# A change to a kernel

A Trainium2 kernel in raw Bass. Each change is traced through the code before it is run; then its result is given, and at the end why.

## The inputs

From the reference program:

~~~python
D_MODEL = 1024
BATCH = 1
SEQ = 512
DEPTH = 1
DEC_BATCH = 8
DEC_SEQ = 16
PAST_LEN = 256
CHUNK = 64
Q_BLOCK = 128
N_HEADS = 8
QK_HEAD_DIM = 64
V_HEAD_DIM = 2 * QK_HEAD_DIM
ATTN_WIDTH = N_HEADS * V_HEAD_DIM
D_RNN = 1024
N_RNN_BLOCKS = 8
RNN_BLOCK = D_RNN // N_RNN_BLOCKS
CONV_WIDTH = 4
RG_C = 8.0
N_GROUPS = 4
EXPERTS_PER_GROUP = 4
N_EXPERTS = N_GROUPS * EXPERTS_PER_GROUP
TOP_K_IN_GROUP = 2
D_EXPERT = 512
N_BRANCHES = 2
EPS = 1e-6
Q_COLS = N_HEADS * 2 * QK_HEAD_DIM
K_COLS = N_HEADS * 2 * QK_HEAD_DIM
V_COLS = ATTN_WIDTH
IN_WIDTH = Q_COLS + K_COLS + V_COLS + 2 * D_RNN + N_BRANCHES * D_MODEL
kernel_name = 'hybrid_diffattn_rglru_hmoe_stream_step'
~~~

The reference program's inputs, by name, type and shape:

~~~text
x_prompt: float32 [1, 512, 1024]
x_sample: float32 [8, 16, 1024]
cache_k: float32 [1, 8, 256, 8, 2, 64]
cache_v: float32 [1, 8, 256, 8, 128]
state_conv: float32 [1, 8, 3, 1024]
state_rnn: float32 [1, 8, 1024]
norm1_g: float32 [1, 1024]
w_in: float32 [1, 1024, 7168]
lambda_q1: float32 [1, 64]
lambda_k1: float32 [1, 64]
lambda_q2: float32 [1, 64]
lambda_k2: float32 [1, 64]
subln_g: float32 [1, 128]
w_attn_proj: float32 [1, 1024, 1024]
conv_w: float32 [1, 4, 1024]
conv_b: float32 [1, 1024]
w_rg_a: float32 [1, 8, 128, 128]
b_rg_a: float32 [1, 1024]
w_rg_i: float32 [1, 8, 128, 128]
b_rg_i: float32 [1, 1024]
rg_lambda: float32 [1, 1024]
w_rnn_proj: float32 [1, 1024, 1024]
b_gate: float32 [1, 2048]
w_out: float32 [1, 1024, 1024]
norm2_g: float32 [1, 1024]
w_group: float32 [1, 1024, 4]
b_group: float32 [1, 4]
w_router: float32 [1, 1024, 16]
b_router: float32 [1, 16]
w1: float32 [1, 16, 1024, 512]
w3: float32 [1, 16, 1024, 512]
w2: float32 [1, 16, 512, 1024]
final_norm_g: float32 [1024]
~~~

## The kernel

This version passes the check below. Parts that the changes do not touch are left out, as marked.

~~~python
from contextlib import ExitStack
import numpy as np
import concourse.bass as bass
from concourse import mybir
F32 = mybir.dt.float32
I32 = mybir.dt.int32
ACT = mybir.ActivationFunctionType
ALU = mybir.AluOpType
AX = mybir.AxisListType
P = 128
D = 1024
KT = D // P
SEQ, NS, DS, PAST = 512, 8, 16, 256
NQ = SEQ // P
TOK = SEQ + NS * DS
TT = TOK // P
# ... lines 17 to 20 left out
NE = NG * EG
FE = 512
# ... lines 23 to 28 left out
NSEL = 2 * TOK
OVMAX = (NSEL - NE) // P
NBLK = NE + OVMAX
CREDIT = 1
# ... lines 33 to 37 left out
K_ID, K_ONE, K_TRI, K_SEL, K_M0, K_M1, K_MASKQ, K_MASKV, K_IND, K_MST, K_EID, K_BLK, K_TOK = (
    0, 128, 256, 384, 448, 449, 450, 578, 642, 898, 1026, 1042, 1051)
NK = K_TOK + TT
# ... lines 41 to 61 left out
class Chain:
    def __init__(self, eng, sem, start=0):
        self.eng, self.sem, self.base, self.n = eng, sem, start, 0
    def at(self, base):
        self.base, self.n = base, 0
    def __call__(self, ins):
        self.n += 1
        ins.then_inc(self.sem, 1)
        self.eng.wait_ge(self.sem, self.base + self.n)
def build(nc, A, O):
    top = ExitStack()
    with top:
        def sb(name, shape, dt=F32, ctx=top):
            return ctx.enter_context(nc.sbuf_tensor(name, shape, dt))
        def sem(name):
            return top.enter_context(nc.semaphore(name))
        bank = [top.enter_context(nc.psum_tensor(f"bank{i}", [P, 512], F32)) for i in range(8)]
        cst = sb("cst", [P, NK])
        ident = cst[:, K_ID:K_ID + P]
# ... lines 81 to 86 left out
        eps_t = sb("eps_t", [P, 1])
        xn2_d = nc.dram_tensor("xn2_scratch", (TOK, D), F32, kind="Internal").ap()
        idx_d = nc.dram_tensor("block_tokens", (NBLK * P, 1), I32, kind="Internal").ap()
        y_d = nc.dram_tensor("block_outputs", (NBLK * P, D), F32, kind="Internal").ap()
# ... lines 91 to 115 left out
        with nc.Block() as block:
            @block.sync
            def _(sp_):
                sp_.dma_start(cst[:, :], A["shape_constants"]).then_inc(cst_in, 16)
# ... lines 120 to 129 left out
                for i, n in enumerate(("lambda_q1", "lambda_k1", "lambda_q2", "lambda_k2")):
                    sp_.dma_start(lvec[:, i, :], A[n].to_broadcast([P, DH])).then_inc(lam_in, 16)
                sp_.dma_start(subln[:, :], A["subln_g"].rearrange("l d -> d l")).then_inc(lam_in, 16)
                sp_.wait_ge(zidx_set, 1)
                sp_.dma_start(idx_d.rearrange("(b p) o -> b (p o)", p=P), zidx[:, :]).then_inc(idx_zeroed, 16)
                sp_.wait_ge(idx_zeroed, 16)
            @block.gpsimd
            def _(pool):
# ... lines 138 to 140 left out
                for b in range(NE, NBLK):
                    pool.dma_start(y_d[b * P:(b + 1) * P, :], zero[:, :]).then_inc(y_zeroed, 16)
                pool.wait_ge(y_zeroed, 16 * OVMAX)
            @block.scalar
            def _(act):
# ... lines 146 to 151 left out
                nc.scalar.activation(ss1[:, 1, :], ss1[:, 0, :], ACT.Sqrt, scale=1.0 / D,
                                     bias=eps_t[:, 0:1]).then_inc(roots1, 1)
# ... lines 154 to 158 left out
            def _(dve):
                chain = Chain(dve, dve1)
                nc.vector.memset(eps_t[:, :], EPS).then_inc(eps_set, 1)
# ... lines 162 to 288 left out
        def wait_unit(eng, h, name):
            eng.wait_ge(pr_done, h * NU + (UNITS.index(name) + 1))
        with nc.Block() as block:
            @block.sync
            def _(sp_):
# ... lines 294 to 307 left out
                def store_kv(h, par):
                    sp_.wait_ge(pr_dve, CREDIT + h * len(ON_DVE) + TT)
                    for j, n in enumerate(("k", "v")):
# ... lines 311 to 315 left out
                        sp_.dma_start(outp[:, :, bass.ds(h * P, P)], kvt[par][:, 0:NQ, j, :]).then_inc(kv_stored[par], 16)
                        sp_.dma_start(outs[:, bass.ds(h * P, P)], kvt[par][:, NQ, j, :]).then_inc(kv_stored[par], 16)
# ... lines 318 to 342 left out
            def _(pe):
# ... lines 344 to 396 left out
                with pe.Fori(0, H // 2) as i:
                    for par in range(2):
                        h = i * 2 + par
                        pe.wait_ge(w_in[par], i * 80 + 80)
                        for t in range(TT):
                            ring_wait(h, par, f"kv{t}")
                            for k in range(KT):
                                mm = nc.tensor.matmul(unit_bank(f"kv{t}")[:, 0:2 * P], xnT[:, k, t * P:(t + 1) * P],
                                                      wb[par][:, k, 1:3, :], start=(k == 0), stop=(k == KT - 1))
# ... lines 406 to 408 left out
                        for n, ts in enumerate(((0, 1), (2, 3), (4,))):
                            ring_wait(h, par, f"kT{n}")
                            pe.wait_ge(pr_dve, CREDIT + h * len(ON_DVE) + (ts[-1] + 1))
                            for t in ts:
                                mm = nc.tensor.transpose(unit_bank(f"kT{n}")[:, (t % 2) * P:(t % 2 + 1) * P],
                                                         kvt[par][:, t, 0, :], ident)
                            mm.then_inc(pr_done, 1)
                        pe.wait_ge(kc_in, h * 16 + 16)
                        for u in range(4):
                            turn_wait(h, par, u)
                            for n in range(4):
                                mm = nc.tensor.transpose(tbank(par, u)[:, n * P:(n + 1) * P],
                                                         kc[:, 4 * u + n, :], ident)
# ... lines 422 to 424 left out
                        for g in range(2):
# ... lines 426 to 428 left out
                            nc.tensor.matmul(bank[3 + g][:, KNEW:SKEYS], cst[0:NS, K_IND + g * P:K_IND + (g + 1) * P],
                                             cst[0:NS, K_MST:K_MST + P], start=False, stop=True)
# ... lines 431 to 476 left out
            def _(act):
                def softmax_exp(h, u, n):
                    act.wait_ge(max_ready, h * 5 + (u + 1))
                    for m in range(2):
                        ins = nc.scalar.activation(ebuf[u % 2][:, m, 0:n], bank[3 + m][:, 0:n], ACT.Exp,
                                                   bias=stat[:, u, 2 + m:3 + m], scale=SCALE,
                                                   accum_out=stat[:, u, 4 + m:5 + m])
                    ins.then_inc(exp_done, 1)
                def turned(h, par, u, out, n):
                    act.wait_ge(pt_done, h * NT + (u + 1))
                    nc.scalar.activation(out, bank[5 + (par * NT + u) % 2][:, 0:n], ACT.Copy).then_inc(pt_out, 1)
                act.wait_ge(init2, 3)
                with act.Fori(0, H // 2) as i:
                    for par in range(2):
                        h = i * 2 + par
                        wait_unit(act, h, "q0")
                        nc.scalar.activation(qT[:, 0:HALF], unit_bank("q0")[:, 0:HALF], ACT.Copy).then_inc(pr_act, 1)
                        wait_unit(act, h, "q1")
                        qs = unit_bank("q1")[:, SEQ - HALF:HALF].rearrange("p (b q) -> p b q", q=DS)
                        for m in range(2):
                            rows = slice(m * DH, (m + 1) * DH)
                            nc.scalar.activation(qbd[rows, :, m, :], qs[rows], ACT.Copy)
                        nc.scalar.activation(qT[:, HALF:TOK], unit_bank("q1")[:, 0:HALF], ACT.Copy).then_inc(pr_act, 1)
                        for n, (c0, c1) in enumerate(((0, 256), (256, 512), (512, 640))):
                            wait_unit(act, h, f"kT{n}")
                            nc.scalar.activation(kT[:, c0:c1], unit_bank(f"kT{n}")[:, 0:c1 - c0], ACT.Copy) \
# ... lines 503 to 511 left out
                        nc.scalar.activation(gr[:, 0:HALF], unit_bank("gr0")[:, 0:HALF], ACT.Copy).then_inc(pr_act, 1)
# ... lines 513 to 515 left out
                        nc.scalar.activation(gr[:, HALF:TOK], unit_bank("gr1")[:, 0:HALF], ACT.Copy).then_inc(pr_act, 1)
# ... lines 517 to 519 left out
                        for name, out, c in (("ra0", thr, R_BA), ("ra1", thr, R_BA), ("ri0", thi, R_BI)):
                            wait_unit(act, h, name)
                            s = slice(HALF * int(name[2]), HALF * int(name[2]) + HALF)
                            nc.scalar.activation(out[:, s], unit_bank(name)[:, 0:HALF], ACT.Tanh,
                                                 bias=hcol[par][:, c:c + 1], scale=0.5).then_inc(pr_act, 1)
# ... lines 525 to 527 left out
                        nc.scalar.activation(thi[:, HALF:TOK], unit_bank("ri1")[:, 0:HALF], ACT.Tanh,
                                             bias=hcol[par][:, R_BI:R_BI + 1], scale=0.5).then_inc(pr_act, 1)
                        turned(h, par, 8, wT[1][:, 0:4 * P], 4 * P)
                        act.wait_ge(pr_act, CREDIT + h * len(ON_ACT) + len(ON_ACT))
                        nc.scalar.activation(ra[:, :], thr[:, :], ACT.Tanh, bias=hcol[par][:, C_SP2:C_SP2 + 1],
                                             scale=hcol[par][:, C_SP2:C_SP2 + 1]).then_inc(decay, 1)
                        act.wait_ge(gcube, h + 1)
                        nc.scalar.activation(gw[:, :], gw[:, :], ACT.Tanh, scale=GELU_C).then_inc(gtanh, 1)
# ... lines 536 to 538 left out
                        nc.scalar.activation(oms[:, NQ:2 * NQ], oms[:, 0:NQ], ACT.Sqrt, scale=1.0 / DV,
                                             bias=eps_t[:, 0:1]).then_inc(roots2, 1)
            @block.vector
            def _(dve):
                chain = Chain(dve, dve2)
                def row_max(h, u, n):
                    for m in range(2):
                        ins = nc.vector.tensor_reduce(stat[:, u, m:m + 1], bank[3 + m][:, 0:n], AX.X, ALU.max)
# ... lines 547 to 559 left out
                with dve.Fori(0, H // 2) as i:
                    for par in range(2):
# ... lines 562 to 582 left out
                        for g in range(2):
                            ins = nc.vector.tensor_scalar(selc[:, g, :], cst[:, K_SEL:K_SEL + 64],
# ... lines 585 to 602 left out
                        nc.vector.tensor_scalar(stc[:, bass.ds(h, 1), 0:3], xpad[:, SEQ:SEQ + 3]
                                                .rearrange("p (o c) -> p o c", o=1), 1.0, None, ALU.mult)
                        nc.vector.tensor_scalar(stc[:, bass.ds(h, 1), 3:27].rearrange("p o (b w) -> p (o b) w", w=3),
                                                spad[:, :, DS:DS + 3], 1.0, None, ALU.mult)
                        dve.wait_ge(os_done, h + 1)
                        nc.vector.tensor_scalar(oTs[:, bass.ds(h, 1), :], bank[7][:, 0:P]
# ... lines 609 to 626 left out
                        ins = nc.vector.tensor_tensor(oraw[:, :, :], bank[7][:, :].rearrange("p (t c) -> p t c", c=DV),
                                                      stat[:, 1:5, 6:7].to_broadcast([P, NQ, DV]), ALU.mult)
# ... lines 629 to 631 left out
                        nc.vector.tensor_reduce(oms[:, 0:NQ], osq[:, :, :], AX.X, ALU.add).then_inc(ms_ready, 1)
# ... lines 633 to 646 left out
                        nc.vector.tensor_scalar(stc[:, bass.ds(h, 1), 27:28], rh[:, SEQ - 1:SEQ]
                                                .rearrange("p (o c) -> p o c", o=1), 1.0, None, ALU.mult)
                        nc.vector.tensor_scalar(
                            stc[:, bass.ds(h, 1), 28:36],
# ... lines 651 to 654 left out
                        nc.vector.scalar_tensor_tensor(
                            yT[:, bass.ds(h, 1), :], rh[:, :].rearrange("p (o c) -> p o c", o=1), 0.5,
# ... lines 657 to 659 left out
                        nc.vector.tensor_tensor(
                            on[:, bass.ds(h, 1), :, :].rearrange("p o t c -> p (o t) c"), oraw[:, :, :],
                            oms[:, 2 * NQ:3 * NQ].rearrange("p (t o) -> p t o", o=1).to_broadcast([P, NQ, DV]),
# ... lines 663 to 665 left out
            def _(pool):
                for s in (pr_act, pr_dve, pt_out, exp_done, op_out, rnn_done, *kv_stored):
                    pool.sem_inc(s, CREDIT)
# ... lines 669 to 674 left out
def build_rest(nc, A, O, v):
    top, mid, bank, cst, ident, ones = (v[n] for n in ("top", "mid", "bank", "cst", "ident", "ones"))
    sb, sem, eps_t, pcol, subln = (v[n] for n in ("sb", "sem", "eps_t", "pcol", "subln"))
    xnT, yT, on, oTs, stc = (v[n] for n in ("xnT", "yT", "on", "oTs", "stc"))
    xn2_d, idx_d, y_d, xp, xs = (v[n] for n in ("xn2_d", "idx_d", "y_d", "xp", "xs"))
    def sbr(name, shape, ctx, dt=F32):
        return ctx.enter_context(nc.sbuf_tensor(name, shape, dt, side="right"))
    x2 = sbr("x2", [P, TT, D], top)
    late = ExitStack()
    mT = sbr("mT", [P, KT, TOK], late)
    wo = sbr("wo", [P, KT, D], late)
    st3 = ExitStack()
    attnT = sb("attnT", [P, KT, TOK], ctx=st3)
    wm = [sb(f"wm{i}", [P, KT, 4, P], ctx=st3) for i in range(2)]
# ... lines 689 to 692 left out
    srow2 = sb("srow2", [P, D], ctx=st3)
# ... lines 694 to 702 left out
    gate0 = 5 * D
    with nc.Block() as block:
        @block.sync
        def _(sp_):
            def load(n, par):
                for j, src in enumerate((w_cols[:, :, bass.ds(gate0 + n * P, P)],
                                         A["w_attn_proj"][0].rearrange("(k p) n -> p k n", p=P)[:, :, bass.ds(n * P, P)],
                                         w_cols[:, :, bass.ds(gate0 + D + n * P, P)],
                                         A["w_rnn_proj"][0].rearrange("(k p) n -> p k n", p=P)[:, :, bass.ds(n * P, P)])):
                    sp_.dma_start(wm[par][:, :, j, :], src).then_inc(wm_in[par], 16)
                sp_.dma_start(gcol[par][:, :], pcol[:, bass.ds(n, 1), R_GA:R_GR + 1]
# ... lines 714 to 719 left out
            with sp_.Fori(0, KT // 2 - 1) as i:
# ... lines 721 to 725 left out
            for dst, r0, r1 in ((O["new_conv_prompt"][0, 0], 0, 3),
                                (O["new_conv_sample"][0].rearrange("b w d -> (b w) d"), 3, 27),
                                (O["new_rnn_prompt"][0], 27, 28), (O["new_rnn_sample"][0], 28, 36)):
                sp_.dma_start(dst, srow2[r0:r1, :]).then_inc(st_stored, 16)
            sp_.wait_ge(st_stored, 64)
        @block.tensor
        def _(pe):
# ... lines 733 to 736 left out
            for g in range(2):
                for k in range(4):
                    mm = nc.tensor.transpose(bank[2 + g][:, k * P:(k + 1) * P], stc[:, 4 * g + k, :], ident)
                mm.then_inc(oms_done, 1)
            for h in range(H):
# ... lines 742 to 745 left out
                for t in range(NQ):
                    mm = nc.tensor.transpose(bank[4 + h % 4][:, t * P:(t + 1) * P], on[:, h, t, :], ident)
# ... lines 748 to 751 left out
            with pe.Fori(0, KT // 2) as i:
                for par in range(2):
                    n = i * 2 + par
                    pe.wait_ge(wm_in[par], i * 80 + 80)
                    for j, kind in enumerate(KINDS):
# ... lines 757 to 761 left out
                        for half in range(2):
                            for k in range(KT):
                                mm = nc.tensor.matmul(bank[2 * j + half][:, 0:HALF], wm[par][:, k, j, :],
                                                      src[:, k, half * HALF:(half + 1) * HALF],
                                                      start=(k == 0), stop=(k == KT - 1))
                            mm.then_inc(mg_done, 1)
        @block.gpsimd
        def _(pool):
            for s in (mg_act, mg_dve, merged):
                pool.sem_inc(s, CREDIT)
        @block.scalar
        def _(act):
            for g in range(2):
                act.wait_ge(oms_done, g + 1)
                nc.scalar.activation(tg[:, g, 0:512], bank[g][:, :], ACT.Sqrt, scale=1.0 / DV,
                                     bias=eps_t[:, 0:1]).then_inc(oroot, 1)
            for h in range(H):
# ... lines 779 to 781 left out
                nc.scalar.activation(attnT[:, h, 0:SEQ], bank[4 + h % 4][:, :], ACT.Copy,
                                     scale=subln[:, 0:1]).then_inc(at_out, 1)
            act.wait_ge(os_norm, 2)
            with act.Fori(0, KT // 2) as i:
                for par in range(2):
# ... lines 787 to 789 left out
                    for j, kind in enumerate(KINDS):
                        for half in range(2):
# ... lines 792 to 794 left out
                            nc.scalar.activation(tg[:, j // 2, half * HALF:(half + 1) * HALF],
                                                 bank[2 * j + half][:, 0:HALF], ACT.Tanh,
                                                 bias=gcol[par][:, j // 2:j // 2 + 1], scale=0.5).then_inc(mg_act, 1)
        @block.vector
        def _(dve):
# ... lines 800 to 812 left out
            with dve.Fori(0, KT // 2) as i:
                for par in range(2):
                    n = i * 2 + par
                    for j, kind in enumerate(KINDS):
                        if kind[0] == "g":
                            continue
                        dst = m1 if kind[0] == "a" else m2
                        for half in range(2):
                            s = slice(half * HALF, (half + 1) * HALF)
                            dve.wait_ge(mg_done, n * NM + (2 * j + half + 1))
                            dve.wait_ge(mg_act, CREDIT + n * 4 + (2 * (j // 2) + half + 1))
                            nc.vector.scalar_tensor_tensor(dst[:, s], tg[:, j // 2, s], 1.0,
                                                           bank[2 * j + half][:, 0:HALF], ALU.add, ALU.mult) \
                                .then_inc(mg_dve, 1)
                    dve.wait_ge(mg_dve, CREDIT + n * 4 + 4)
                    nc.vector.tensor_tensor(mT[:, bass.ds(n, 1), :], m1[:, :].rearrange("p (o c) -> p o c", o=1),
                                            m2[:, :].rearrange("p (o c) -> p o c", o=1), ALU.add).then_inc(merged, 1)
    st3.close()
    mid.close()
    w13 = [sb(f"w13_{i}", [P, 2, KT, FE]) for i in range(2)]
# ... lines 833 to 839 stand in the diff
    w3s = A["w3"][0].rearrange("e (k p) f -> e p k f", p=P)
    w2s = A["w2"][0].rearrange("e (k p) n -> e p k n", p=P)
    def load13(eng, e, par, s):
        for j, src in enumerate((w1s, w3s)):
            eng.dma_start(w13[par][:, j, :, :], src[bass.ds(e, 1)].rearrange("o p k f -> p (o k) f")).then_inc(s, 16)
    def load2(eng, e, par, s):
        eng.dma_start(w2b[par][:, :, :], w2s[bass.ds(e, 1)].rearrange("o p k n -> p (o k) n")).then_inc(s, 16)
    st4 = ExitStack()
    g2 = sb("g2", [P, D], ctx=st4)
    xn2 = [sb(f"xn2_{i}", [P, D], ctx=st4) for i in range(2)]
    xn2T = sb("xn2T", [P, KT, P], ctx=st4)
    sq4 = sb("sq4", [P, 512], ctx=st4)
    wr = sb("wr", [P, KT, NG + NE], ctx=st4)
    rb = sb("rb", [P, NG + NE], ctx=st4)
    lg = sb("lg", [P, TT, NG + NE], ctx=st4)
    ss4 = sb("ss4", [P, 4, TT], ctx=st4)
    sm = sb("sm", [P, TT, 64], ctx=st4)
# ... lines 857 to 865 stand in the diff
    xn2_stored = [sem(f"xn2_stored{i}") for i in range(2)]
    x2t_done, x2t_out, rt_done, rt_out = sem("x2t_done"), sem("x2t_out"), sem("rt_done"), sem("rt_out")
    gl_ready, ge_ready, ranks_done, oh_ready = sem("gl_ready"), sem("ge_ready"), sem("ranks_done"), sem("oh_ready")
    slots_ready, scattered, dve4, act4 = sem("slots_ready"), sem("scattered"), sem("dve4"), sem("act4")
    with nc.Block() as block:
        @block.sync
        def _(sp_):
            sp_.dma_start(g2[:, :], A["norm2_g"].to_broadcast([P, D])).then_inc(r_in, 16)
            sp_.dma_start(wr[:, :, 0:NG], A["w_group"][0].rearrange("(k p) n -> p k n", p=P)).then_inc(r_in, 16)
            sp_.dma_start(wr[:, :, NG:], A["w_router"][0].rearrange("(k p) n -> p k n", p=P)).then_inc(r_in, 16)
            sp_.dma_start(rb[:, 0:NG], A["b_group"].to_broadcast([P, NG])).then_inc(r_in, 16)
            sp_.dma_start(rb[:, NG:], A["b_router"].to_broadcast([P, NE])).then_inc(r_in, 16)
            for e in range(2):
                load13(sp_, e, e, w13_in[e])
                load2(sp_, e, e, w2_in[e])
            for t in range(TT):
                sp_.wait_ge(xn2_ready, t + 1)
                sp_.dma_start(xn2_d[t * P:(t + 1) * P, :], xn2[t % 2][:, :]).then_inc(xn2_stored[t % 2], 16)
            sp_.wait_ge(xn2_stored[0], 48)
            sp_.wait_ge(xn2_stored[1], 32)
        @block.gpsimd
        def _(pool):
            pool.wait_ge(slots_ready, 1)
            for t in range(TT):
                for k in range(2):
                    pool.indirect_dma_start(idx_d, bass.IndirectOffsetOnAxis(ap=slot[:, k, t:t + 1], axis=0),
# ... lines 892 to 894 left out
        def _(pe):
            pe.wait_ge(x2_in, 16 * TT)
            pe.wait_ge(wo_in, 16)
            def route(t):
# ... lines 899 to 901 left out
                for half in range(2):
                    for k in range(4):
                        c = (4 * half + k) * P
                        mm = nc.tensor.transpose(bank[4 + half][:, k * P:(k + 1) * P], xn2[t % 2][:, c:c + P], ident)
                    mm.then_inc(x2t_done, 1)
                pe.wait_ge(x2t_out, 2 * t + 2)
                for k in range(KT):
                    mm = nc.tensor.matmul(bank[6][:, t * 32:t * 32 + NG + NE], xn2T[:, k, :], wr[:, k, :],
                                          start=(k == 0), stop=(k == KT - 1))
                mm.then_inc(rt_done, 1)
            pe.wait_ge(r_in, 80)
            for t in range(TT):
                for half in range(2):
# ... lines 915 to 917 left out
                    for k in range(KT):
                        mm = nc.tensor.matmul(bank[u % 4][:, :], mT[:, k, t * P:(t + 1) * P],
                                              wo[:, k, half * 512:(half + 1) * 512],
                                              start=(k == 0), stop=(k == KT - 1))
# ... lines 922 to 926 left out
            for t in range(TT):
                for s in range(t + 1):
                    nc.tensor.matmul(bank[7][:, t * NE:(t + 1) * NE], ones if s < t else cst[:, K_TRI:K_TRI + P],
# ... lines 930 to 935 left out
        def _(act):
            for t in range(TT):
# ... lines 938 to 950 left out
                nc.scalar.activation(ss4[:, 3, t:t + 1], ss4[:, 2, t:t + 1], ACT.Sqrt, scale=1.0 / D,
                                     bias=eps_t[:, 0:1]).then_inc(root4, 1)
# ... lines 953 to 955 left out
                nc.scalar.activation(xn2T[:, 0:4, :].rearrange("p k q -> p (k q)"), bank[4][:, :], ACT.Copy) \
                    .then_inc(x2t_out, 1)
                act.wait_ge(x2t_done, 2 * t + 2)
                nc.scalar.activation(xn2T[:, 4:8, :].rearrange("p k q -> p (k q)"), bank[5][:, :], ACT.Copy) \
# ... lines 960 to 963 left out
        def _(dve):
# ... lines 965 to 980 left out
            chain(nc.vector.tensor_tensor(
                lg[:, :, :], bank[6][:, 0:TT * 32].rearrange("p (t c) -> p t c", c=32)[:, :, 0:NG + NE],
                rb[:, :].rearrange("p (o c) -> p o c", o=1).to_broadcast([P, TT, NG + NE]), ALU.add))
            def col(i, n=1):
                return sm[:, :, i:i + n]
            def tt(out, a, b, op):
                chain(nc.vector.tensor_tensor(out, a, b, op))
# ... lines 988 to 992 left out
            def first_max(src, top_, hot, t0):
                chain(nc.vector.tensor_reduce(top_, src, AX.X, ALU.max))
                tt(hot, src, top_.to_broadcast([P, TT, 4]), ALU.is_equal)
                seen = col(t0)
                ts(seen, hot[:, :, 0:1], -1.0, 1.0, ALU.mult, ALU.add)
                for j in range(1, 4):
                    tt(hot[:, :, j:j + 1], hot[:, :, j:j + 1], seen, ALU.mult)
                    if j < 3:
                        tt(seen, seen, hot[:, :, j:j + 1], ALU.subtract)
# ... lines 1002 to 1004 left out
            tt(col(0, 4), lg[:, :, 0:NG], gmax.to_broadcast([P, TT, 4]), ALU.subtract)
            tt(ein, lg[:, :, NG:NG + EG], ghot[:, :, 0:1].to_broadcast([P, TT, EG]), ALU.mult)
            for g in range(1, NG):
                tt(col(48, 4), lg[:, :, NG + g * EG:NG + (g + 1) * EG],
                   ghot[:, :, g:g + 1].to_broadcast([P, TT, EG]), ALU.mult)
                tt(ein, ein, col(48, 4), ALU.add)
            first_max(ein, e1, f1, 18)
            ts(col(48, 4), f1, -1.0, 1.0, ALU.mult, ALU.add)
            tt(em, ein, col(48, 4), ALU.mult)
            ts(col(52, 4), f1, -BIG, None, ALU.mult)
            tt(em, em, col(52, 4), ALU.add)
            first_max(em, e2, f2, 19)
            nc.vector.tensor_tensor(col(4), e2, e1, ALU.subtract).then_inc(gl_ready, 1)
            for g in range(NG):
                for k, f in enumerate((f1, f2)):
                    ins = nc.vector.tensor_tensor(oh[:, k, :, g * EG:(g + 1) * EG], f,
                                                  ghot[:, :, g:g + 1].to_broadcast([P, TT, EG]), ALU.mult)
# ... lines 1022 to 1024 left out
            chain(nc.vector.tensor_reduce(col(56), col(8, 4), AX.X, ALU.add))
            ts(col(57), col(12), 1.0, None, ALU.add)
            tt(col(56), col(56), col(57), ALU.mult)
            chain(nc.vector.reciprocal(col(58), col(56)))
            ts(wgt[:, 0, :], sm[:, :, 58], 1.0, None, ALU.mult)
            tt(wgt[:, 1, :], sm[:, :, 58], sm[:, :, 12], ALU.mult)
            dve.wait_ge(ranks_done, 1)
            cnt, ov, pre, tmp = (ex[:, i, :] for i in range(4))
            chain(nc.vector.tensor_copy(cnt, bank[7][:, TT * NE:(TT + 1) * NE]))
            ts(ov, cnt, float(P), None, ALU.is_gt)
            for j in range(2, TT):
                ts(tmp, cnt, float(j * P), None, ALU.is_gt)
                tt(ov, ov, tmp, ALU.add)
            a, b = ex[:, 4, :], ex[:, 5, :]
            chain(nc.vector.tensor_copy(a, ov))
            for d in (1, 2, 4, 8):
                chain(nc.vector.tensor_copy(b[:, 0:d], a[:, 0:d]))
                tt(b[:, d:], a[:, d:], a[:, 0:NE - d], ALU.add)
                a, b = b, a
            tt(pre, a, ov, ALU.subtract)
            incl = a
            r, q, z = rk[:, 0, :, :], rk[:, 1, :, :], rk[:, 2, :, :]
            chain(nc.vector.tensor_copy(r, bank[7][:, 0:TT * NE].rearrange("p (t e) -> p t e", e=NE)))
            ts(q, r, float(P), None, ALU.is_ge)
            for j in range(2, TT):
                ts(z, r, float(j * P), None, ALU.is_ge)
                tt(q, q, z, ALU.add)
            chain(nc.vector.scalar_tensor_tensor(r, q, -float(P), r, ALU.mult, ALU.add))
            ts(z, q, 0.0, None, ALU.is_gt)
            ts(tmp, pre, float(NE - 1), None, ALU.add)
            tt(tmp, tmp, cst[:, K_EID:K_EID + NE], ALU.subtract)
            def per_expert(x):
                return x.rearrange("p (o e) -> p o e", o=1).to_broadcast([P, TT, NE])
            tt(q, q, per_expert(tmp), ALU.add)
            tt(q, q, z, ALU.mult)
            tt(q, q, per_expert(cst[:, K_EID:K_EID + NE]), ALU.add)
            chain(nc.vector.scalar_tensor_tensor(r, q, float(P), r, ALU.mult, ALU.add))
            for k in range(2):
# ... lines 1063 to 1097 stand in the diff
            self.h_done = sem(f"{tag}_h_done")
            self.th_ready = sem(f"{tag}_th_ready")
            self.s_ready = sem(f"{tag}_s_ready")
            self.gg_ready = sem(f"{tag}_gg_ready")
            self.ht_done = sem(f"{tag}_ht_done")
            self.ht_out = sem(f"{tag}_ht_out")
# ... lines 1104 to 1114 stand in the diff
        pe.wait_ge(S.xt_dve, CREDIT + e)
# ... lines 1116 to 1323 stand in the diff
    sq6 = sb("sq6", [P, D], ctx=st6)
    yo = [sb(f"yo{i}", [P, D], ctx=st6) for i in range(2)]
    ss6 = sb("ss6", [P, 3, TT], ctx=st6)
    yg_in = [sem(f"yg_in{i}") for i in range(2)]
    yo_stored = [sem(f"yo_stored{i}") for i in range(2)]
    x3_ready, sq6_ready, root6, yo_ready, dve6 = sem("x3_ready"), sem("sq6_ready"), sem("root6"), sem("yo_ready"), sem("dve6")
    yp = O["y_prompt"].rearrange("b (t p) d -> p (b t) d", p=P)
    ysm = O["y_sample"].rearrange("b s d -> (b s) d")
    with nc.Block() as block:
        @block.gpsimd
        def _(pool):
            for t in range(TT):
                if t >= 2:
                    pool.wait_ge(x3_ready, t - 1)
                for k in range(2):
                    pool.indirect_dma_start(yg[t % 2][:, k, :], None, y_d,
                                            bass.IndirectOffsetOnAxis(ap=slot[:, k, t:t + 1], axis=0)) \
                        .then_inc(yg_in[t % 2], 16)
        @block.vector
        def _(dve):
# ... lines 1344 to 1361 left out
        def _(act):
            for t in range(TT):
# ... lines 1364 to 1367 left out
                nc.scalar.activation(ss6[:, 1, t:t + 1], ss6[:, 0, t:t + 1], ACT.Sqrt, scale=1.0 / D,
                                     bias=eps_t[:, 0:1]).then_inc(root6, 1)
        @block.sync
        def _(sp_):
            sp_.wait_ge(gf_in, 16)
# ... lines 1373 to 1382 left out
_OUTS = [("y_prompt", (1, SEQ, D)), ("y_sample", (NS, DS, D)),
         ("new_k_prompt", (1, 1, SEQ, H, 2, DH)), ("new_v_prompt", (1, 1, SEQ, H, DV)),
         ("new_conv_prompt", (1, 1, CW - 1, D)), ("new_rnn_prompt", (1, 1, D)),
         ("new_k_sample", (1, NS, DS, H, 2, DH)), ("new_v_sample", (1, NS, DS, H, DV)),
         ("new_conv_sample", (1, NS, CW - 1, D)), ("new_rnn_sample", (1, NS, D))]
# ... lines 1388 to 1399 left out
~~~

## The check

Each version is built for the chip and then run in the instruction-level simulator with its race detector on. The run must end, and the outputs must be finite and agree with the reference within bounds. A version can fail by a data race, a semaphore race, a deadlock, NaN or inf, wrong values, a read of memory that it has not written, or a refusal by the build. The simulator fills memory that was never written with NaN and refuses most reads of bytes that still belong to an earlier tile.

## Change 1, to the kernel above

~~~diff
--- before.py
+++ after.py
@@ -833,7 +833,8 @@
     w2b = [sb(f"w2_{i}", [P, FE // P, D]) for i in range(2)]
     wgt = sb("wgt", [P, 2, TT])
     slot = sb("slot", [P, 2, TT], I32)
-    ovn = sb("ovn", [1, 16], I32)
+    ovc = sb("ovc", [1, NE], I32)
+    ovp = sb("ovp", [1, NE + 1], I32)
     w13_in = [sem(f"w13_in{i}") for i in range(2)]
     w2_in = [sem(f"w2_in{i}") for i in range(2)]
     w1s = A["w1"][0].rearrange("e (k p) f -> e p k f", p=P)
@@ -857,9 +858,6 @@
     oh = sb("oh", [P, 3, TT, NE], ctx=st4)
     rk = sb("rk", [P, 3, TT, NE], ctx=st4)
     ex = sb("ex", [P, 8, NE], ctx=st4)
-    ob = sb("ob", [1, OVMAX, NE], ctx=st4)
-    ovtmp = sb("ovtmp", [1, OVMAX, NE], ctx=st4)
-    obs = sb("obs", [1, 16], ctx=st4)
     toki = sb("toki", [P, TT], I32, ctx=st4)
     r_in, mo_done, x2_ready = sem("r_in"), sem("mo_done"), sem("x2_ready")
     ss_ready, root4, rec4, xn2_ready = sem("ss_ready"), sem("root4"), sem("rec4"), sem("xn2_ready")
@@ -1063,35 +1061,33 @@
                 tt(z, r, oh[:, k, :, :], ALU.mult)
                 chain(nc.vector.tensor_reduce(col(60 + k), z, AX.X, ALU.add))
                 chain(nc.vector.tensor_copy(slot[:, k, :], sm[:, :, 60 + k]))
-            ebc = [x[0:1].rearrange("p (o e) -> p o e", o=1).to_broadcast([1, OVMAX, NE])
-                   for x in (pre, incl, cst[:, K_EID:K_EID + NE])]
-            blk = cst[0:1, K_BLK:K_BLK + OVMAX].rearrange("p (b o) -> p b o", o=1).to_broadcast([1, OVMAX, NE])
-            tt(ob[:, :, :], blk, ebc[0], ALU.is_ge)
-            tt(ob[:, :, :], ob[:, :, :], ebc[2], ALU.mult)
-            chain(nc.vector.tensor_copy(ovtmp[:, :, :], ob[:, :, :]))
-            tt(ob[:, :, :], blk, ebc[1], ALU.is_lt)
-            tt(ob[:, :, :], ob[:, :, :], ovtmp[:, :, :], ALU.mult)
-            chain(nc.vector.memset(obs[:, :], 0.0))
-            chain(nc.vector.tensor_reduce(obs[:, 0:OVMAX], ob[:, :, :], AX.X, ALU.add))
-            chain(nc.vector.tensor_copy(obs[:, 15:16], incl[0:1, NE - 1:NE]))
-            chain(nc.vector.tensor_copy(ovn[:, :], obs[:, :]))
+            chain(nc.vector.tensor_copy(ovc[:, :], ov[0:1]))
+            chain(nc.vector.tensor_copy(ovp[:, 0:NE], pre[0:1]))
+            chain(nc.vector.tensor_copy(ovp[:, NE:], incl[0:1, NE - 1:NE]))
             chain(nc.vector.tensor_copy(toki[:, :], cst[:, K_TOK:K_TOK + TT]))
-            nc.vector.memset(obs[:, 0:1], 0.0).then_inc(slots_ready, 1)
+            nc.vector.memset(ex[:, 7, :], 0.0).then_inc(slots_ready, 1)
     st4.close()
     late.close()
     gf = sb("gf", [P, D])
     st5 = ExitStack()
-    idxt = [sb(f"idxt{i}", [P, 1], I32, ctx=st5) for i in range(2)]
-    xg = [sbr(f"xg{i}", [P, D], st5) for i in range(2)]
-    xeT = [sbr(f"xeT{i}", [P, KT, P], st5) for i in range(2)]
-    th = sbr("th", [P, FE], st5)
-    gg = [sbr(f"gg{i}", [P, FE], st5) for i in range(2)]
-    hT = sbr("hT", [P, FE], st5)
-    ysb = [sbr(f"ysb{i}", [P, D], st5) for i in range(2)]
-    gf_in, gate_set, held = sem("gf_in"), sem("gate_set"), sem("held")
+    gf_in = sem("gf_in")
+    passed = sem("passed")
+    held = [sem("held_ex"), sem("held_ov")]
+    gate_set = sem("gate_set")
     gate = sb("gate", [P, 4], ctx=st5)
-    class Sems:
+    class Blocks:
         def __init__(self, tag, pars):
+            self.pars = pars
+            self.idx = [sb(f"{tag}_idx{i}", [P, 1], I32, ctx=st5) for i in range(pars)]
+            self.xg = [sbr(f"{tag}_xg{i}", [P, D], st5) for i in range(pars)]
+            self.xeT = [sbr(f"{tag}_xeT{i}", [P, KT, P], st5) for i in range(pars)]
+            self.th = sbr(f"{tag}_th", [P, FE], st5)
+            self.gg = [sbr(f"{tag}_gg{i}", [P, FE], st5) for i in range(pars)]
+            self.hT = sbr(f"{tag}_hT", [P, FE], st5)
+            self.y = [sbr(f"{tag}_y{i}", [P, D], st5) for i in range(pars)]
+            self.idx_in = [sem(f"{tag}_idx_in{i}") for i in range(pars)]
+            self.xg_in = [sem(f"{tag}_xg_in{i}") for i in range(pars)]
+            self.y_stored = [sem(f"{tag}_y_stored{i}") for i in range(pars)]
             self.xt_done = sem(f"{tag}_xt_done")
             self.xt_act = sem(f"{tag}_xt_act")
             self.xt_dve = sem(f"{tag}_xt_dve")
@@ -1104,11 +1100,7 @@
             self.y_done = sem(f"{tag}_y_done")
             self.y_act = sem(f"{tag}_y_act")
             self.y_dve = sem(f"{tag}_y_dve")
-            self.idx_in = [sem(f"{tag}_idx_in{i}") for i in range(pars)]
-            self.xg_in = [sem(f"{tag}_xg_in{i}") for i in range(pars)]
-            self.y_stored = [sem(f"{tag}_y_stored{i}") for i in range(pars)]
-    M, V = Sems("ex", 2), Sems("ov", 1)
-    ov_w_in = sem("ov_w_in")
+    M, V = Blocks("ex", 2), Blocks("ov", 1)
     def pe_turn(pe, S, e, i, par):
         pe.wait_ge(S.xg_in[par], i * 16 + 16)
         pe.wait_ge(S.xt_act, CREDIT + e)
@@ -1116,208 +1108,202 @@
         for half in range(2):
             for k in range(4):
                 c = (4 * half + k) * P
-                mm = nc.tensor.transpose(bank[half][:, k * P:(k + 1) * P], xg[par][:, c:c + P], ident)
+                mm = nc.tensor.transpose(bank[half][:, k * P:(k + 1) * P], S.xg[par][:, c:c + P], ident)
         mm.then_inc(S.xt_done, 1)
-    def pe_up(pe, S, e, i, par, w_sem, w_val):
-        pe.wait_ge(w_sem, w_val)
+    def pe_up(pe, S, e, i, par, wp):
         pe.wait_ge(S.gg_ready, CREDIT + e)
         pe.wait_ge(S.xt_act, CREDIT + e + 1)
         pe.wait_ge(S.xt_dve, CREDIT + e + 1)
         for j in range(2):
             for k in range(KT):
-                mm = nc.tensor.matmul(bank[2 + j][:, :], xeT[par][:, k, :], w13[par][:, j, k, :],
+                mm = nc.tensor.matmul(bank[2 + j][:, :], S.xeT[par][:, k, :], w13[wp][:, j, k, :],
                                       start=(k == 0), stop=(k == KT - 1))
         mm.then_inc(S.h_done, 1)
-    def pe_down(pe, S, e, par, w_sem, w_val):
+    def pe_turn_h(pe, S, e, par):
         pe.wait_ge(S.gg_ready, CREDIT + e + 1)
         for k in range(FE // P):
-            mm = nc.tensor.transpose(bank[4][:, k * P:(k + 1) * P], gg[par][:, k * P:(k + 1) * P], ident)
+            mm = nc.tensor.transpose(bank[4][:, k * P:(k + 1) * P], S.gg[par][:, k * P:(k + 1) * P], ident)
         mm.then_inc(S.ht_done, 1)
-        pe.wait_ge(w_sem, w_val)
+    def pe_down(pe, S, e, wp):
         pe.wait_ge(S.y_act, CREDIT + e)
         pe.wait_ge(S.y_dve, CREDIT + e)
         pe.wait_ge(S.ht_out, e + 1)
         for half in range(2):
             for k in range(FE // P):
-                mm = nc.tensor.matmul(bank[5 + half][:, :], hT[:, k * P:(k + 1) * P],
-                                      w2b[par][:, k, half * 512:(half + 1) * 512],
+                mm = nc.tensor.matmul(bank[5 + half][:, :], S.hT[:, k * P:(k + 1) * P],
+                                      w2b[wp][:, k, half * 512:(half + 1) * 512],
                                       start=(k == 0), stop=(k == FE // P - 1))
         mm.then_inc(S.y_done, 1)
-    def act_turn(act, S, e, par):
+    def act_up(act, S, e, par):
         act.wait_ge(S.xt_done, CREDIT + e + 1)
-        nc.scalar.activation(xeT[par][:, 0:4, :].rearrange("p k q -> p (k q)"), bank[0][:, :], ACT.Copy) \
+        nc.scalar.activation(S.xeT[par][:, 0:4, :].rearrange("p k q -> p (k q)"), bank[0][:, :], ACT.Copy) \
             .then_inc(S.xt_act, 1)
-    def act_up(act, S, e, par):
         act.wait_ge(S.h_done, e + 1)
         act.wait_ge(S.s_ready, CREDIT + e)
-        nc.scalar.activation(th[:, :], bank[2][:, :], ACT.Tanh, scale=0.5).then_inc(S.th_ready, 1)
+        nc.scalar.activation(S.th[:, :], bank[2][:, :], ACT.Tanh, scale=0.5).then_inc(S.th_ready, 1)
     def act_down(act, S, e, i, par, row0):
         act.wait_ge(S.ht_done, e + 1)
-        nc.scalar.activation(hT[:, :], bank[4][:, :], ACT.Copy).then_inc(S.ht_out, 1)
+        nc.scalar.activation(S.hT[:, :], bank[4][:, :], ACT.Copy).then_inc(S.ht_out, 1)
         act.wait_ge(S.y_stored[par], CREDIT + i * 16)
         act.wait_ge(S.y_done, CREDIT + e + 1)
-        nc.scalar.activation(ysb[par][:, 0:512], bank[5][:, :], ACT.Copy).then_inc(S.y_act, 1)
+        nc.scalar.activation(S.y[par][:, 0:512], bank[5][:, :], ACT.Copy).then_inc(S.y_act, 1)
         act.wait_ge(S.y_act, CREDIT + e + 1)
         act.wait_ge(S.y_dve, CREDIT + e + 1)
-        act.dma_start(y_d[bass.ds(row0, P), :], ysb[par][:, :]).then_inc(S.y_stored[par], 16)
-    def dve_turn(dve, S, e, par):
+        act.dma_start(y_d[bass.ds(row0, P), :], S.y[par][:, :]).then_inc(S.y_stored[par], 16)
+    def dve_up(dve, S, e, par):
         dve.wait_ge(S.xt_done, CREDIT + e + 1)
-        nc.vector.tensor_copy(xeT[par][:, 4:8, :].rearrange("p k q -> p (k q)"), bank[1][:, :]).then_inc(S.xt_dve, 1)
-    def dve_up(dve, S, e, par):
+        nc.vector.tensor_copy(S.xeT[par][:, 4:8, :].rearrange("p k q -> p (k q)"), bank[1][:, :]) \
+            .then_inc(S.xt_dve, 1)
         dve.wait_ge(S.th_ready, e + 1)
-        nc.vector.scalar_tensor_tensor(gg[par][:, :], th[:, :], 1.0, bank[2][:, :], ALU.add, ALU.mult) \
+        nc.vector.scalar_tensor_tensor(S.gg[par][:, :], S.th[:, :], 1.0, bank[2][:, :], ALU.add, ALU.mult) \
             .then_inc(S.s_ready, 1)
         dve.wait_ge(S.s_ready, CREDIT + e + 1)
-        nc.vector.scalar_tensor_tensor(gg[par][:, :], gg[par][:, :], 0.5, bank[3][:, :], ALU.mult, ALU.mult) \
+        nc.vector.scalar_tensor_tensor(S.gg[par][:, :], S.gg[par][:, :], 0.5, bank[3][:, :], ALU.mult, ALU.mult) \
             .then_inc(S.gg_ready, 1)
     def dve_down(dve, S, e, i, par):
         dve.wait_ge(S.y_stored[par], CREDIT + i * 16)
         dve.wait_ge(S.y_done, CREDIT + e + 1)
-        nc.vector.tensor_copy(ysb[par][:, 512:D], bank[6][:, :]).then_inc(S.y_dve, 1)
-    def overflow_blocks(eng):
-        return eng.value_load(ovn[0:1, 15:16], min_val=0, max_val=OVMAX)
+        nc.vector.tensor_copy(S.y[par][:, 512:D], bank[6][:, :]).then_inc(S.y_dve, 1)
+    def each_overflow(eng, e, step):
+        n = eng.value_load(ovc[0:1, bass.ds(e, 1)], min_val=0, max_val=TT - 1)
+        with eng.If(n > 0):
+            first = eng.value_load(ovp[0:1, bass.ds(e, 1)], min_val=0, max_val=OVMAX - 1)
+            end = eng.value_load(ovp[0:1, bass.ds(e + 1, 1)], min_val=0, max_val=OVMAX)
+            with eng.Fori(first, end) as j:
+                step(j)
+    def all_overflow(eng):
+        return eng.value_load(ovp[0:1, NE:NE + 1], min_val=0, max_val=OVMAX)
     with nc.Block() as block:
         @block.sync
         def _(sp_):
-            def load_idx(row0, par, s):
-                sp_.dma_start(idxt[par][:, :], idx_d[bass.ds(row0, P), :]).then_inc(s, 16)
+            def load_idx(row0, dst, s):
+                sp_.dma_start(dst[:, :], idx_d[bass.ds(row0, P), :]).then_inc(s, 16)
+            def load_overflow_idx(j):
+                sp_.wait_ge(V.xt_done, CREDIT + j)
+                load_idx(j * P + NE * P, V.idx[0], V.idx_in[0])
+            for e in range(2):
+                load_idx(e * P, M.idx[e], M.idx_in[e])
             sp_.dma_start(gf[:, :], A["final_norm_g"].rearrange("(o d) -> o d", o=1).to_broadcast([P, D])) \
                 .then_inc(gf_in, 16)
-            for e in range(2):
-                load_idx(e * P, e, M.idx_in[e])
             with sp_.Fori(0, NE // 2 - 1) as i:
                 for par in range(2):
                     e = i * 2 + (2 + par)
                     sp_.wait_ge(M.xg_in[par], i * 16 + 16)
-                    load_idx(e * P, par, M.idx_in[par])
-                    sp_.wait_ge(M.h_done, i * 2 + (1 + par))
+                    load_idx(e * P, M.idx[par], M.idx_in[par])
+                    each_overflow(sp_, i * 2 + par, load_overflow_idx)
+                    sp_.wait_ge(passed, i * 2 + (1 + par))
                     load13(sp_, e, par, w13_in[par])
                     sp_.wait_ge(M.y_done, CREDIT + i * 2 + (1 + par))
                     load2(sp_, e, par, w2_in[par])
-            n = overflow_blocks(sp_)
-            with sp_.If(n > 0):
-                sp_.wait_ge(M.y_done, CREDIT + NE)
-                with sp_.Fori(0, n) as j:
-                    e = sp_.value_load(ovn[0:1, bass.ds(j, 1)], min_val=0, max_val=NE - 1)
-                    sp_.wait_ge(V.y_done, CREDIT + j)
-                    load13(sp_, e, 0, ov_w_in)
-                    load2(sp_, e, 0, ov_w_in)
-                    load_idx(j * P + NE * P, 0, V.idx_in[0])
+            for e in (NE - 2, NE - 1):
+                each_overflow(sp_, e, load_overflow_idx)
         @block.gpsimd
         def _(pool):
-            def hold_waits(n):
-                pool.wait_ge(held, CREDIT + n)
-                nc.gpsimd.tensor_tensor(gate[:, 1:2], gate[:, 0:1], gate[:, 0:1], ALU.add).then_inc(held, 1)
             for S in (M, V):
                 for s in (S.xt_act, S.xt_dve, S.gg_ready, S.s_ready, S.y_act, S.y_dve, S.xt_done, S.y_done,
                           *S.y_stored):
                     pool.sem_inc(s, CREDIT)
-            pool.sem_inc(held, CREDIT)
+            for s in held:
+                pool.sem_inc(s, CREDIT)
             nc.gpsimd.memset(gate[:, 0:1], 0.0).then_inc(gate_set, 1)
             pool.wait_ge(gate_set, 1)
-            def gather(S, e, i, par):
-                pool.wait_ge(S.xt_done, CREDIT + e)
-                pool.wait_ge(S.idx_in[par], i * 16 + 16)
-                hold_waits(e + (NE - 2))
-                pool.indirect_dma_start(xg[par][:, :], None, xn2_d,
-                                        bass.IndirectOffsetOnAxis(ap=idxt[par][:, 0:1], axis=0)) \
+            def gather(S, par):
+                pool.indirect_dma_start(S.xg[par][:, :], None, xn2_d,
+                                        bass.IndirectOffsetOnAxis(ap=S.idx[par][:, 0:1], axis=0)) \
                     .then_inc(S.xg_in[par], 16)
+            def hold_waits(s, n):
+                pool.wait_ge(held[s], CREDIT + n)
+                nc.gpsimd.tensor_tensor(gate[:, s + 1:s + 2], gate[:, 0:1], gate[:, 0:1], ALU.add) \
+                    .then_inc(held[s], 1)
+            def gather_overflow(j):
+                pool.wait_ge(V.xt_done, CREDIT + j)
+                pool.wait_ge(V.idx_in[0], j * 16 + 16)
+                hold_waits(1, j)
+                gather(V, 0)
             for e in range(2):
                 pool.wait_ge(M.idx_in[e], 16)
-                pool.indirect_dma_start(xg[e][:, :], None, xn2_d,
-                                        bass.IndirectOffsetOnAxis(ap=idxt[e][:, 0:1], axis=0)) \
-                    .then_inc(M.xg_in[e], 16)
+                gather(M, e)
             with pool.Fori(0, NE // 2 - 1) as i:
                 for par in range(2):
+                    each_overflow(pool, i * 2 + par, gather_overflow)
                     pool.wait_ge(M.xt_done, CREDIT + i * 2 + (1 + par))
                     pool.wait_ge(M.idx_in[par], i * 16 + 32)
-                    hold_waits(i * 2 + par)
-                    pool.indirect_dma_start(xg[par][:, :], None, xn2_d,
-                                            bass.IndirectOffsetOnAxis(ap=idxt[par][:, 0:1], axis=0)) \
-                        .then_inc(M.xg_in[par], 16)
-            n = overflow_blocks(pool)
-            with pool.If(n > 0):
-                pool.wait_ge(M.xt_done, CREDIT + NE)
-                with pool.Fori(0, n) as j:
-                    gather(V, j, j, 0)
+                    hold_waits(0, i * 2 + par)
+                    gather(M, par)
+            for e in (NE - 2, NE - 1):
+                each_overflow(pool, e, gather_overflow)
         @block.tensor
         def _(pe):
-            for e in range(2):
-                pe_turn(pe, M, e, 0, e)
-                pe_up(pe, M, e, 0, e, w13_in[e], 32)
-                if e:
-                    pe_down(pe, M, 0, 0, w2_in[0], 16)
+            def up(e, i, par):
+                pe_turn(pe, M, e, i, par)
+                pe.wait_ge(w13_in[par], i * 32 + 32)
+                pe_up(pe, M, e, i, par, par)
+                def overflow(j):
+                    pe.wait_ge(w2_in[par], i * 16 + 16)
+                    pe.wait_ge(M.gg_ready, CREDIT + e + 1)
+                    pe.wait_ge(M.y_act, e - 1 + CREDIT)
+                    pe.wait_ge(M.y_dve, e - 1 + CREDIT)
+                    pe_turn(pe, V, j, j, 0)
+                    pe_up(pe, V, j, j, 0, par)
+                    pe_turn_h(pe, V, j, 0)
+                    pe_down(pe, V, j, par)
+                    pe.wait_ge(V.y_act, CREDIT + j + 1)
+                    pe.wait_ge(V.y_dve, CREDIT + j + 1)
+                each_overflow(pe, e, overflow)
+                nc.tensor.matmul(bank[7][:, 0:2], ident, cst[:, 0:2], start=True, stop=True).then_inc(passed, 1)
+            def down(e, i, par):
+                pe_turn_h(pe, M, e, par)
+                pe.wait_ge(w2_in[par], i * 16 + 16)
+                pe_down(pe, M, e, par)
+            up(0, 0, 0)
+            up(1, 0, 1)
+            down(0, 0, 0)
             with pe.Fori(1, NE // 2) as i:
-                for par in range(2):
-                    e = i * 2 + par
-                    pe_turn(pe, M, e, i, par)
-                    pe_up(pe, M, e, i, par, w13_in[par], i * 32 + 32)
-                    if par:
-                        pe_down(pe, M, i * 2, 0, w2_in[0], i * 16 + 16)
-                    else:
-                        pe_down(pe, M, i * 2 - 1, 1, w2_in[1], i * 16)
-            pe_down(pe, M, NE - 1, 1, w2_in[1], 16 * (NE // 2))
-            n = overflow_blocks(pe)
-            with pe.If(n > 0):
-                for s in (M.gg_ready, M.y_act, M.y_dve, M.xt_act, M.xt_dve):
-                    pe.wait_ge(s, CREDIT + NE)
-                with pe.Fori(0, n) as j:
-                    pe_turn(pe, V, j, j, 0)
-                    pe_up(pe, V, j, j, 0, ov_w_in, j * 48 + 48)
-                    pe_down(pe, V, j, 0, ov_w_in, j * 48 + 48)
+                up(i * 2, i, 0)
+                down(i * 2 - 1, i - 1, 1)
+                up(i * 2 + 1, i, 1)
+                down(i * 2, i, 0)
+            down(NE - 1, NE // 2 - 1, 1)
         @block.scalar
         def _(act):
-            for e in range(2):
-                act_turn(act, M, e, e)
-                act_up(act, M, e, e)
-                if e:
-                    act_down(act, M, 0, 0, 0, 0)
+            def up(e, par):
+                act_up(act, M, e, par)
+                def overflow(j):
+                    act_up(act, V, j, 0)
+                    act_down(act, V, j, j, 0, j * P + NE * P)
+                each_overflow(act, e, overflow)
+            up(0, 0)
+            up(1, 1)
+            act_down(act, M, 0, 0, 0, 0)
             with act.Fori(1, NE // 2) as i:
-                for par in range(2):
-                    e = i * 2 + par
-                    act_turn(act, M, e, par)
-                    act_up(act, M, e, par)
-                    if par:
-                        act_down(act, M, i * 2, i, 0, i * (2 * P))
-                    else:
-                        act_down(act, M, i * 2 - 1, i - 1, 1, i * (2 * P) - P)
+                up(i * 2, 0)
+                act_down(act, M, i * 2 - 1, i - 1, 1, i * (2 * P) - P)
+                up(i * 2 + 1, 1)
+                act_down(act, M, i * 2, i, 0, i * (2 * P))
             act_down(act, M, NE - 1, NE // 2 - 1, 1, (NE - 1) * P)
             for s in M.y_stored:
                 act.wait_ge(s, CREDIT + 16 * (NE // 2))
-            n = overflow_blocks(act)
+            n = all_overflow(act)
             with act.If(n > 0):
-                act.wait_ge(M.s_ready, CREDIT + NE)
-                with act.Fori(0, n) as j:
-                    act_turn(act, V, j, 0)
-                    act_up(act, V, j, 0)
-                    act_down(act, V, j, j, 0, j * P + NE * P)
                 act.wait_ge(V.y_stored[0], CREDIT + n * 16)
-                nc.scalar.activation(gate[:, 2:3], eps_t[:, 0:1], ACT.Copy)
+                nc.scalar.activation(gate[:, 3:4], eps_t[:, 0:1], ACT.Copy)
         @block.vector
         def _(dve):
-            for e in range(2):
-                dve_turn(dve, M, e, e)
-                dve_up(dve, M, e, e)
-                if e:
-                    dve_down(dve, M, 0, 0, 0)
-            with dve.Fori(1, NE // 2) as i:
-                for par in range(2):
-                    e = i * 2 + par
-                    dve_turn(dve, M, e, par)
-                    dve_up(dve, M, e, par)
-                    if par:
-                        dve_down(dve, M, i * 2, i, 0)
-                    else:
-                        dve_down(dve, M, i * 2 - 1, i - 1, 1)
-            dve_down(dve, M, NE - 1, NE // 2 - 1, 1)
-            n = overflow_blocks(dve)
-            with dve.If(n > 0):
-                for s in M.y_stored:
-                    dve.wait_ge(s, CREDIT + 16 * (NE // 2))
-                with dve.Fori(0, n) as j:
-                    dve_turn(dve, V, j, 0)
+            def up(e, par):
+                dve_up(dve, M, e, par)
+                def overflow(j):
                     dve_up(dve, V, j, 0)
                     dve_down(dve, V, j, j, 0)
+                each_overflow(dve, e, overflow)
+            up(0, 0)
+            up(1, 1)
+            dve_down(dve, M, 0, 0, 0)
+            with dve.Fori(1, NE // 2) as i:
+                up(i * 2, 0)
+                dve_down(dve, M, i * 2 - 1, i - 1, 1)
+                up(i * 2 + 1, 1)
+                dve_down(dve, M, i * 2, i, 0)
+            dve_down(dve, M, NE - 1, NE // 2 - 1, 1)
     st5.close()
     st6 = ExitStack()
     yg = [sb(f"yg{i}", [P, 2, D], ctx=st6) for i in range(2)]
~~~

### Trace

1. Hunks in order.
 - `ovn` becomes `ovc` [1,16] and `ovp` [1,17], both I32.
 - `ob`, `ovtmp`, `obs` are dropped. The router tail copies `ov`, `pre` and the last `incl` into the new tables; the final memset moves to `ex[:, 7, :]`.
 - `Sems` becomes `Blocks`: V gets its own idx, xg, xeT, th, gg, hT and y. `held` becomes a pair; `passed` is new; `ov_w_in` is gone.
 - `pe_down` is split into `pe_turn_h` and `pe_down`. The turn helpers merge into the up helpers. `each_overflow` and `all_overflow` are new.
 - SP, Pool, PE, ACT and DVE now run expert e's overflow blocks right after e's main up phase, reusing `w13[par]` and `w2b[par]`. Bank 7 takes a small matmul that raises `passed`.

2. Tables. `ov[0:1]` is [1,16] into `ovc`; `pre[0:1]` fills columns 0..15 of `ovp`; `incl[0:1, NE-1:NE]` fills column 16. Every byte later loaded is written. `pre[e+1]` equals `pre[e]+ov[e]`, so `Fori(first, end)` runs `ov[e]` times. Each copy goes through `chain`, and `slots_ready` follows. TOK = 640, so `ov` is at most 4 = TT-1, and OVMAX = (1280-16)//128 = 9. If `n > 0`, `first` is at most 8. The bounds hold.

3. Space. V adds xg 4, xeT 4, th 2, gg 2, hT 2 and y 4 KiB, which is 18 KiB on top of 32. With w13 64, w2b 32, x2 20, gf 4 and cst about 4, the visible total is about 174 KiB of roughly 208. Omitted top-level tensors cannot be summed, but this visible total is not near the limit. The added semaphore count is one net.

4. Do V's PSUM uses collide with M's? Banks 0/1: `pe_up` for M has waited on `M.xt_act` and `M.xt_dve` at CREDIT+e+1. Banks 2/3: `pe.wait_ge(M.gg_ready, CREDIT + e + 1)`. Bank 4: the M down of e-2 waited on `ht_out`. Banks 5/6: downs 0..e-2 give e-1 evacuations, and the waits are `e - 1 + CREDIT`. On leaving, PE waits on `V.y_act` and `V.y_dve` at CREDIT+j+1, having passed `V.ht_out`. All closed.

5. Can `w13[par]` be overwritten while overflow still reads it? `passed` is raised by a matmul after all overflow matmuls of e. The Trainium skill's TensorE page states that MATMULs start and complete in program order, so `passed >= e+1` covers the reads. `w2b[par]` is reloaded after `M.y_done` for e, which follows e's overflow. Closed. Bank 7 has no other user in this block, and `ident` and `cst[:, 0:2]` are legal operands.

6. V buffers across blocks. idx j loads after `V.xt_done >= 1+j`, so gather j-1 has landed. xg j is gathered after the same count. xeT, gg and hT are rewritten behind PE-ordered semaphores, and y behind `V.y_stored`. `hold_waits(1, j)` waits for 1+j and raises by one. No semaphore here can be met by a wrong increment.

7. Now the cross-engine order, expert 0. SP at i=0, par=0: waits `M.xg_in[0] >= 16`, loads idx 2, runs `each_overflow(sp_, 0, ...)`, waits `passed >= 1`, issues `load13(2)`. PE in `up(0)` needs V's gather for expert 0, whose idx SP issues before waiting `passed`. Overflow of expert 0 proceeds.

8. SP next executes `sp_.wait_ge(M.y_done, CREDIT + i * 2 + (1 + par))`, that is 2, for par=0. The credit gives 1; the second count comes from PE's `down(0)`. PE's order is `up(0)`, `up(1)`, `down(0)`. Is anything needed inside `up(1)` still behind SP's wait? If expert 1 has overflow, PE's `pe_turn(pe, V, ...)` waits `V.xg_in`; Pool's `gather_overflow` waits `V.idx_in[0]`; that index DMA is in `each_overflow(sp_, 1, ...)`, at par=1, behind the wait on `M.y_done >= 2`. SP waits for `down(0)`, `down(0)` stands behind `up(1)` on PE, and `up(1)` waits for SP. This is a cycle.

9. A middle expert, e=6. SP reaches its overflow at i=3, par=0, after i=2, par=1, which waited `M.y_done >= 1+6`, needing `down(5)`. PE at i=3 runs `up(6)` and then `down(5)`. The same cycle appears. Last trips: for e=14, SP has first to pass i=6, par=1, with `M.y_done >= 15`, needing `down(13)`, which PE issues after `up(14)`. Cycle again. For e=15, SP needs only `down(13)`, which precedes `up(15)`; that one is free. So experts 1 to 14 all close the cycle whenever they overflow by even one block, and experts 0 and 15 do not.

10. Does another line feed `V.idx_in`? It is raised only by `load_overflow_idx` in SP. No credit is given to it in the Pool's list. The cycle is not broken by a credit: `V.xt_done` has one, but the wait that blocks is on `M.y_done`.

11. Without any overflow, does the main pipeline move? SP waits `passed >= 1`, then `M.y_done >= 2`; PE's `up(1)` needs only preloaded weights, and `down(0)` follows. `up(2)` needs `w13_in[0] >= 64`, issued after `passed >= 1`. `down(1)` uses preloaded w2. It runs. At e=3, w13 comes after SP's load2(2), whose wait is for `down(0)`; this precedes `up(3)`. Fine.

12. Does the check's routing overflow? 1280 selections over 16 experts average 80, and overflow needs more than 128 on one expert. The drawn weights and biases are not shown, so the counts cannot be computed. Attention can give tokens a shared component, and biases can skew groups; the separate overflow machinery being reshaped to save weight reloads suggests it is exercised. This is likely, not certain.

13. Weighing: memory order, banks and table reads close. The one fault is the circular wait SP → `M.y_done` → PE `down(e-1)` → PE `up(e)` overflow → Pool → SP, certain on every schedule once one of experts 1..14 exceeds 128 rows. If none does, the version should pass, and the riskiest access is then the `w13` reload closed by `passed`. The forecast is a hang.

Verdict before the run: it deadlocks (chance of passing: 23 in 100).

### Result

The version deadlocked.

~~~text
DeadlockException: Deadlock detected!
simulate(): machine quiescent with 7 timeline(s) still parked — deadlock:
  Core 0: PE waits for PL, PL waits for SP, SP waits for PE.
  The program has branches, so an instruction said to be still to come may never run.
  Core 0: PE is stuck at I-4277 (RegisterAlu, just before kernel.py:1111): ov_xg_in0 (Sem221) is 0 and must be >= 16. PL I-3536 (DMACopy, kernel.py:1211) adds 16 on each pass of its loop, and PL is stuck in that loop at I-3608; 3 more instructions would add to it.
  Core 0: PL is stuck at I-3608 (EventSemaphore, just before kernel.py:1216): ov_idx_in0 (Sem220) is 0 and must be >= 16. SP I-3250 (DMACopy, kernel.py:1180) adds 16 on each pass of its loop, and SP is stuck in that loop at I-3265; 3 more instructions would add to it.
  Core 0: SP is stuck at I-3265 (DMACopy, kernel.py:847): ex_y_done (Sem217) is 5 and must be >= 6. PE I-4189 (Matmult, kernel.py:1133) adds 1 on each pass of its loop, and PE is stuck in that loop at I-4277; 2 more instructions would add to it.
  Core 0: ACT is stuck at I-4691 (Activation, kernel.py:1139): ov_xt_done (Sem223) is 1 and must be >= 2. PE I-4122 (Matmult, kernel.py:1111) adds 1 on each pass of its loop, and PE is stuck in that loop at I-4277; 1 more instruction would add to it.
  Core 0: DVE is stuck at I-5040 (TensorCopy, kernel.py:1155): ov_xt_done (Sem223) is 1 and must be >= 2. PE I-4122 (Matmult, kernel.py:1111) adds 1 on each pass of its loop, and PE is stuck in that loop at I-4277; 1 more instruction would add to it.
~~~

## Trying a fix

Step 8's cycle, at expert 5: SP needs `ex_y_done` 6, PE's `down(4)`, which follows `up(5)`; that needs `ov_xg_in0` 16, and Pool `ov_idx_in0` 16. SP must issue expert e+1's overflow indices before waiting for `down(e)`, which keeps PE's order.

~~~diff
--- before.py
+++ after.py
@@ -1186,4 +1186,5 @@
             sp_.dma_start(gf[:, :], A["final_norm_g"].rearrange("(o d) -> o d", o=1).to_broadcast([P, D])) \
                 .then_inc(gf_in, 16)
+            each_overflow(sp_, 0, load_overflow_idx)
             with sp_.Fori(0, NE // 2 - 1) as i:
                 for par in range(2):
@@ -1191,11 +1192,10 @@
                     sp_.wait_ge(M.xg_in[par], i * 16 + 16)
                     load_idx(e * P, M.idx[par], M.idx_in[par])
-                    each_overflow(sp_, i * 2 + par, load_overflow_idx)
                     sp_.wait_ge(passed, i * 2 + (1 + par))
                     load13(sp_, e, par, w13_in[par])
+                    each_overflow(sp_, i * 2 + (1 + par), load_overflow_idx)
                     sp_.wait_ge(M.y_done, CREDIT + i * 2 + (1 + par))
                     load2(sp_, e, par, w2_in[par])
-            for e in (NE - 2, NE - 1):
-                each_overflow(sp_, e, load_overflow_idx)
+            each_overflow(sp_, NE - 1, load_overflow_idx)
         @block.gpsimd
         def _(pool):
~~~

Expert 0 is served before the loop, experts 1 to 14 inside it and 15 after it. Each overflow finds its `w13` and `w2b` loads and the Pool's preceding main index already issued. The `passed` and `M.y_done` waits still guard both reloads, and no buffer or count changes. The risk is a fault in the overflow code that the hang kept from running: a race in the branches or wrong values. The orders on V's semaphores close, so a pass is likely. Chance of passing: 84 in 100.

The patched version passed the check.

The run confirms that the ring is gone and that the overflow code behind it passes, though the patched version was not run on a chip. The patch cures the fault: only SP's overflow index calls move. PE's order and the reuse of `w13` and `w2b` stay, so nothing of the change is given up. The other queues show no second place to mend.

## Why change 1 failed

The rule is in the code: each engine runs its own stream in order, so work that PE needs before `down(e)` may not stand behind an SP wait for `down(e)`. Before the change, every engine ran the overflow blocks after its main loop, so no main down stood behind an overflow on PE.

A chip would hang too. The Trainium skill's DMA page puts a DMA's semaphore wait on the issuing sequencer before dispatch, and no other line raises `V.idx_in`.

The trace in hindsight. The trace's forecast of a hang was right. Step 8 decided it, for expert 1; step 9 generalised it to experts 1 to 14, and its range holds when recounted.

Step 1 is false in "The turn helpers merge into the up helpers": only `act_turn` and `dve_turn` do, `pe_turn` stays. It changes nothing later.

Step 12 guessed from undisplayed inputs that overflow was "likely, not certain". The first run settles it: expert 5 overflows, and with `ov_xt_done` still at its credit of 1, experts 0 to 4 had none. Step 3 left the omitted top-level tensors unsummed; the build went through. Steps 4 to 6, on banks, weights and V's buffers, agree with the pass of the patched version.

To carry over. When optional per-item work is inserted into several engine streams, compare its place against every wait already in each stream: here SP's overflow index load for e+1 must come before its wait for `down(e)`, because PE runs `up(e+1)` first.
